# A change to a kernel

A Trainium2 kernel in Tile for eight cores. Each change is traced through the code before it is run; then its result is given, and at the end why.

## The inputs

From the reference program:

~~~python
D_MODEL = 1024
BATCH = 1
SEQ = 1024
DEPTH = 1
CHUNK = 64
Q_BLOCK = 128
A_HEADS = 8
A_HEAD_DIM = 64
B_Q_HEADS = 16
B_KV_HEADS = 2
B_GROUP = B_Q_HEADS // B_KV_HEADS
B_HEAD_DIM = 64
WINDOW = 128
WINDOW_CHUNKS = WINDOW // CHUNK
NUM_BUCKETS = 32
MAX_DISTANCE = 128
TOTAL_HEADS = A_HEADS + B_Q_HEADS
D_FF = 4 * D_MODEL
DEEPNORM_ALPHA = (2 * DEPTH) ** 0.25
DEEPNORM_BETA = (8 * DEPTH) ** -0.25
LN_EPS = 1e-5
NEG_INF = -1e30
A_QK_WIDTH = A_HEADS * 2 * A_HEAD_DIM
A_V_WIDTH = A_HEADS * 2 * A_HEAD_DIM
B_Q_WIDTH = B_Q_HEADS * B_HEAD_DIM
B_KV_WIDTH = B_KV_HEADS * B_HEAD_DIM
IN_WIDTH = 2 * A_QK_WIDTH + A_V_WIDTH + B_Q_WIDTH + 2 * B_KV_WIDTH + 2 * D_MODEL
kernel_name = 'hybrid_diffattn_swa_sink_gated_deepnorm'
_drawn_inputs = setup_float32
def setup_float32(seed: int = 0) -> dict:
    key = jax.random.key(0)
    ks = jax.random.split(key, 24)
    nrm = jax.random.normal
    f_in = D_MODEL ** -0.5
    col_scale = jnp.concatenate([
        jnp.ones((2 * A_QK_WIDTH,)), jnp.full((A_V_WIDTH,), DEEPNORM_BETA),
        jnp.ones((B_Q_WIDTH + B_KV_WIDTH,)), jnp.full((B_KV_WIDTH,), DEEPNORM_BETA),
        jnp.ones((2 * D_MODEL,))]) * f_in
    return {
        'x': nrm(ks[0], (BATCH, SEQ, D_MODEL)),
        'ln_in_g': 1.0 + 0.02 * nrm(ks[1], (D_MODEL,)),
        'ln_in_b': 0.02 * nrm(ks[2], (D_MODEL,)),
        'rel_bias': 0.5 * nrm(ks[3], (NUM_BUCKETS, TOTAL_HEADS)),
        'w_in': nrm(ks[4], (DEPTH, D_MODEL, IN_WIDTH)) * col_scale,
        'lambda_q1': 0.1 * nrm(ks[5], (DEPTH, A_HEAD_DIM)),
        'lambda_k1': 0.1 * nrm(ks[6], (DEPTH, A_HEAD_DIM)),
        'lambda_q2': 0.1 * nrm(ks[7], (DEPTH, A_HEAD_DIM)),
        'lambda_k2': 0.1 * nrm(ks[8], (DEPTH, A_HEAD_DIM)),
        'subln_g': 1.0 + 0.02 * nrm(ks[9], (DEPTH, 2 * A_HEAD_DIM)),
        'sinks': 0.5 * nrm(ks[10], (DEPTH, B_Q_HEADS)),
        'w_branch_a': nrm(ks[11], (DEPTH, A_V_WIDTH, D_MODEL)) * (DEEPNORM_BETA * A_V_WIDTH ** -0.5),
        'w_branch_b': nrm(ks[12], (DEPTH, B_Q_WIDTH, D_MODEL)) * (DEEPNORM_BETA * B_Q_WIDTH ** -0.5),
        'w_out': nrm(ks[13], (DEPTH, D_MODEL, D_MODEL)) * (DEEPNORM_BETA * f_in),
        'ln1_g': 1.0 + 0.02 * nrm(ks[14], (DEPTH, D_MODEL)),
        'ln1_b': 0.02 * nrm(ks[15], (DEPTH, D_MODEL)),
        'w_ff1': nrm(ks[16], (DEPTH, D_MODEL, D_FF)) * (DEEPNORM_BETA * f_in),
        'w_ff2': nrm(ks[17], (DEPTH, D_FF, D_MODEL)) * (DEEPNORM_BETA * D_FF ** -0.5),
        'ln2_g': 1.0 + 0.02 * nrm(ks[18], (DEPTH, D_MODEL)),
        'ln2_b': 0.02 * nrm(ks[19], (DEPTH, D_MODEL)),
    }
def setup_float32(seed=0):
    import zlib
    import numpy as np
    out = dict(_drawn_inputs(seed))
    spreads = {}
    factors = {'lambda_q1': 200.0,
     'lambda_k1': 5.041,
     'lambda_q2': 7.362,
     'lambda_k2': 8.0,
     'subln_g': 26.971,
     'sinks': 200.0,
     'w_branch_b': 14.882,
     'ln1_g': 7.881,
     'ln1_b': 7.885,
     'ln2_g': 24.738,
     'ln2_b': 24.024}
    for name, (base, spread) in spreads.items():
        noise = np.random.default_rng([zlib.crc32(name.encode()), seed]).standard_normal(out[name].shape)
        drawn = base * np.exp(spread * noise) if base else spread * noise
        out[name] = __import__('jax').numpy.asarray(drawn.astype(out[name].dtype))
    for name, factor in factors.items():
        out[name] = (out[name] * factor).astype(out[name].dtype)
    return out
def setup_inputs():
    return {k: jnp.asarray(v).astype(jnp.bfloat16) for k, v in setup_float32(0).items()}
~~~

## The kernel

This version passes the check below. Lines that stand in the diff are not repeated here, as marked.

~~~python
import math
import numpy as np
import concourse.bass as bass
import concourse.tile as tile
from concourse import mybir
F32 = mybir.dt.float32
BF16 = mybir.dt.bfloat16
ACT = mybir.ActivationFunctionType
ALU = mybir.AluOpType
AX = mybir.AxisListType
ALPHA = 2.0 ** 0.25
EPS = 1e-5
NEG = -1e30
GROUPS = [list(range(8))]
def input_shard_spec():
    return {}
def _onehots():
    starts = [0, 1, 2, 3, 4, 5, 6, 7, 8, 12, 16, 23, 32, 46, 64, 91]
    oh = np.zeros((32, 768), np.float32)
    for t in range(384):
        d = t - 255
        n = abs(d)
        b = max(i for i in range(16) if starts[i] <= n)
        if d > 0:
            b += 16
        oh[b, t] = 1.0
        oh[b, 384 + t] += 1.0
        oh[15, 384 + t] -= 1.0
    return oh
def kernel(tc, ins, outs):
    nc = tc.nc
    x = ins["x"][0]
    w_in = ins["w_in"][0]
    out = outs[0][0]
    pid = nc.sync.partition_id()
    kvh = pid // 4
    from contextlib import ExitStack
    with ExitStack() as es:
# ... lines 39 to 46 stand in the diff
        dr = es.enter_context(tc.tile_pool(name="dr", bufs=1, space=bass.MemoryType.DRAM))
        ident = const.tile([128, 128], BF16, name="ident")
        nc.gpsimd.memset(ident[:], 1.0)
        nc.gpsimd.affine_select(out=ident[:], in_=ident[:], compare_op=ALU.is_equal, fill=0.0, base=0, pattern=[[-1, 128]], channel_multiplier=1)
        jrev = const.tile([128, 128], BF16, name="jrev")
        nc.gpsimd.memset(jrev[:], 1.0)
# ... lines 53 to 79 stand in the diff
        load_wq(KB, kvh * 64 + 4096, 64)
# ... lines 81 to 135 stand in the diff
        nc.tensor.matmul(vecp2[:], tbl[:, 0:1], oh[:, 384:768], start=True, stop=True)
        vec = const.tile([3, 384], BF16, name="vec")
        vecA = const.tile([1, 384], BF16, name="vecA")
# ... lines 139 to 193 stand in the diff
            nc.vector.tensor_scalar(rs[:], s2[:], 1.0 / 1024, EPS, ALU.mult, ALU.add)
            nc.gpsimd.tensor_tensor(rs[:], rs[:], epst[:, 0:1], ALU.pow)
            nc.vector.tensor_scalar(dst, src, nm[:], rs[:], ALU.add, ALU.mult)
        hT = sb.tile([128, 8, 1024], BF16, name="hT", tag="big")
        qaT = sb.tile([128, 1024], BF16, name="qaT", tag="s_qaT")
        kaT = sb.tile([128, 1024], BF16, name="kaT", tag="s_kaT")
        qbT = sb.tile([128, 1024], BF16, name="qbT", tag="s_qbT")
        kbT = sb.tile([128, 1024], BF16, name="kbT", tag="s_kbT")
        va = sb.tile([128, 8, 128], BF16, name="va", tag="s_va")
        vb = sb.tile([128, 8, 65], BF16, name="vb", tag="s_vb")
        nc.gpsimd.memset(vb[:, :, 64:65], 1.0)
        cnt = [0]
        def evac_aff(dst, src, scale, bias_):
            cnt[0] += 1
            if cnt[0] % 2:
                nc.scalar.activation(dst, src, ACT.Identity, bias=bias_, scale=scale)
            else:
                nc.vector.tensor_scalar(dst, src, scale, bias_, ALU.mult, ALU.add)
        def evac(dst, src):
            cnt[0] += 1
            if cnt[0] % 2:
                nc.scalar.copy(dst, src)
            else:
                nc.vector.tensor_copy(dst, src)
# ... lines 218 to 224 stand in the diff
                    nc.tensor.transpose(tp[:, t * 128:(t + 1) * 128], xts[half * 4 + t][:, k * 128:(k + 1) * 128], ident[:])
                evac_aff(hT[:, k, half * 512:(half + 1) * 512], tp[:], gb[:, k:k + 1], gb[:, 8 + k:9 + k])
        def proj_T(half, items):
            cs = slice(half * 512, half * 512 + 512)
            for dst, off, sc in items:
                p = ps.tile([128, 512], F32, name="mm", tag="mm")
                for k in range(8):
                    nc.tensor.matmul(p[:], wq[:, k, off:off + 128], hT[:, k, cs], start=(k == 0), stop=(k == 7))
                if sc:
                    nc.scalar.mul(dst[:, cs], p[:], sc)
                else:
                    nc.vector.tensor_copy(dst[:, cs], p[:])
        def proj_V(half):
            for t in range(4):
                tt = half * 4 + t
                p = ps.tile([128, 512], F32, name="mm", tag="mm")
                for k in range(8):
                    nc.tensor.matmul(p[:, 0:192], hT[:, k, tt * 128:(tt + 1) * 128], wq[:, k, VA:VA + 192], start=(k == 0), stop=(k == 7))
                nc.scalar.copy(va[:, tt, :], p[:, 0:128])
# ... lines 244 to 274 stand in the diff
            nc.vector.reciprocal(r[:], sums[:])
            c = st.tile([128, 1], F32, name="c")
            nc.vector.scalar_tensor_tensor(c[:], r[:, 1:2], nlam[:], sums[:, 0:1], ALU.mult, ALU.mult)
            at = wk.tile([128, 1024], BF16, name="at", bufs=2)
            nc.vector.scalar_tensor_tensor(at[:, 0:nk], P[1][:, 0:nk], c[:], P[0][:, 0:nk], ALU.mult, ALU.add)
            tp = ps.tile([128, 1024], BF16, name="tp", tag="tp")
            for j in range(i + 1):
                nc.tensor.transpose(tp[:, j * 128:(j + 1) * 128], at[:, j * 128:(j + 1) * 128], ident[:])
            aT = wk.tile([128, 1024], BF16, name="aT", bufs=2)
            nc.scalar.copy(aT[:, 0:nk], tp[:, 0:nk])
            o = ps.tile([128, 512], F32, name="mm", tag="mm")
            for j in range(i + 1):
                nc.tensor.matmul(o[:, 0:128], aT[:, j * 128:(j + 1) * 128], va[:, j, :], start=(j == 0), stop=(j == i))
            sq = wk.tile([128, 128], BF16, name="sq")
            ss = st.tile([128, 1], F32, name="ss")
            nc.scalar.activation(sq[:], o[:, 0:128], ACT.Square, scale=r[:, 0:1], accum_out=ss[:])
            rr = st.tile([128, 1], F32, name="rr")
            nc.gpsimd.tensor_scalar(rr[:], ss[:], 1.0 / 128, EPS, ALU.mult, ALU.add)
            nc.gpsimd.tensor_tensor(rr[:], rr[:], epst[:, 0:1], ALU.pow)
            nc.gpsimd.tensor_mul(rr[:], rr[:], r[:, 0:1])
            y = wk.tile([128, 128], BF16, name="y")
# ... lines 296 to 311 stand in the diff
                nc.vector.tensor_reduce(mx[:, :, 0:1], S[:, :, 0:1, 128:256], axis=AX.X, op=ALU.max, negate=True)
                nc.vector.tensor_reduce(mx[:, :, 1:2], S[:, :, 1:2, :], axis=AX.X, op=ALU.max, negate=True)
            else:
                nc.vector.tensor_reduce(mx[:], S[:], axis=AX.X, op=ALU.max, negate=True)
            nm = st.tile([128, 2, 2], F32, name="nmb")
            es_ = st.tile([128, 2, 2], F32, name="esb")
# ... lines 318 to 324 stand in the diff
                for b in range(2):
                    o = 128 if (first and b == 0) else 0
                    nc.scalar.activation(pt[:, h, b, o:256], S[:, h, b, o:256], ACT.Exp, bias=nm[:, h, b:b + 1])
                    for kk in range(o // 128, 2):
                        q = len(blocks)
                        nc.tensor.transpose(tp[:, q * 128:(q + 1) * 128], pt[:, h, b, kk * 128:(kk + 1) * 128], ident[:])
                        blocks.append((h, b, kk))
            aT = wk.tile([128, 1024], BF16, name="aT", bufs=2)
            nn = len(blocks) * 128
            nc.vector.tensor_copy(aT[:, 0:nn], tp[:, 0:nn])
            o = ps.tile([128, 2, 2, 65], F32, name="ob", tag="mm")
            for q, (h, b, kk) in enumerate(blocks):
                i = pr * 2 + b
                nc.tensor.matmul(o[:, h, b, :], aT[:, q * 128:(q + 1) * 128], vb[:, i - 1 + kk, :], start=(kk == 0 or (first and b == 0)), stop=(kk == 1))
            den = st.tile([128, 2, 2], F32, name="den")
            nc.vector.tensor_tensor(den[:], o[:, :, :, 64], es_[:], ALU.add)
            nc.vector.reciprocal(den[:], den[:])
            yb = wk.tile([128, 2, 2, 64], BF16, name="yb")
            yp = ps.tile([128, 2, 128], BF16, name="ybp", tag="tp")
            for h in range(2):
# ... lines 345 to 386 stand in the diff
                nc.tensor.transpose(tp[:, k, :], src[:, k * 128:(k + 1) * 128], ident[:])
                if goff is not None:
                    evac_aff(dst[:, k, :], tp[:, k, :], gb[:, goff + k:goff + k + 1], gb[:, goff + 8 + k:goff + 9 + k])
            if goff is None:
# ... lines 391 to 400 stand in the diff
                    nc.tensor.matmul(acc[:, d * 128:(d + 1) * 128], w[k // 4][:, c0:c0 + 128], get(k), start=(k == 0), stop=(k == 7))
                if d % 4 == 3:
                    sl = slice((d - 3) * 128, (d + 1) * 128)
# ... lines 404 to 428 stand in the diff
            for f in range(4):
                for k in range(8):
                    nc.tensor.matmul(p[:, f * 128:(f + 1) * 128], wf1[j][:, k * 512 + f * 128:k * 512 + (f + 1) * 128], h1T[:, k, :], start=(k == 0), stop=(k == 7))
            rl = wk.tile([128, 512], BF16, name="rl", tag="aT", bufs=2)
# ... lines 433 to 453 stand in the diff
~~~

## The check

Each version is built for the chip and then run in the instruction-level simulator with its race detector on. The run must end, and the outputs must be finite and agree with the reference within bounds. A version can fail by a data race, a semaphore race, a deadlock, NaN or inf, wrong values, a read of memory that it has not written, or a refusal by the build. The simulator fills memory that was never written with NaN and refuses most reads of bytes that still belong to an earlier tile. Tile gives a tile its slot at its first write; tiles of one tag take their slots in the order in which the code first writes them, while other ready work may be reordered; a deadlock over slots is found when the kernel is built.

## Change 1, to the kernel above

~~~diff
--- before.py
+++ after.py
@@ -39,8 +39,8 @@
         es.enter_context(nc.allow_non_contiguous_dma(reason="small vectors"))
         const = es.enter_context(tc.tile_pool(name="const", bufs=1))
         sb = es.enter_context(tc.tile_pool(name="sb", bufs=1))
-        wp = es.enter_context(tc.tile_pool(name="wp", bufs=10))
-        xp = es.enter_context(tc.tile_pool(name="xp", bufs=3))
+        wp = es.enter_context(tc.tile_pool(name="wp", bufs=12))
+        xp = es.enter_context(tc.tile_pool(name="xp", bufs=8))
         st = es.enter_context(tc.tile_pool(name="st", bufs=4))
         wk = es.enter_context(tc.tile_pool(name="wk", bufs=2))
         ps = es.enter_context(tc.tile_pool(name="ps", bufs=2, space=bass.MemoryType.PSUM))
@@ -53,27 +53,41 @@
         nc.gpsimd.affine_select(out=jrev[:], in_=jrev[:], compare_op=ALU.is_equal, fill=0.0, base=-127, pattern=[[1, 128]], channel_multiplier=1)
         epst = const.tile([128, 2], F32, name="epst")
         nc.gpsimd.memset(epst[:], -0.5)
-        xts = []
+        xts, xpair = [], []
+        paced = []
+        def pdma(out, in_, depth):
+            d = nc.sync.dma_start(out=out, in_=in_)
+            if len(paced) >= depth:
+                tc.add_manual_dep(d.ins, paced[-depth].ins.name, mybir.DependencyInfo(mybir.DependencyClass.Sync, mybir.DependencyReason.DATA), reason="pace")
+            paced.append(d)
+            return d
+        tbl = const.tile([32, 3], BF16, name="tbl")
+        nc.sync.dma_start(out=tbl[:, 0:1], in_=ins["rel_bias"][:, bass.ds(pid, 1)])
+        nc.sync.dma_start(out=tbl[:, 1:3], in_=ins["rel_bias"][:, bass.ds(pid * 2 + 8, 2)])
+        oh_d = nc.inline_tensor(_onehots(), name="oh_const")
+        oh = const.tile([32, 768], BF16, name="oh")
+        nc.gpsimd.dma_start(out=oh[:], in_=oh_d[:])
         def load_x(t):
-            xt = xp.tile([128, 1024], BF16, name="xt", bufs=9)
-            src = x[t * 128:(t + 1) * 128, :] if t < 8 else x[bass.ds(pid * 128, 128), :]
-            nc.sync.dma_start(out=xt[:], in_=src)
-            return xt
+            if t % 2 == 0:
+                xpair.append(xp.tile([128, 2, 1024], BF16, name="xt", tag="xt", bufs=4))
+            xt = xpair[-1][:, t % 2, :]
+            pdma(xt, x[t * 128:(t + 1) * 128, :], 4)
+            xts.append(xt)
         for t in range(4):
-            xts.append(load_x(t))
+            load_x(t)
         gbrow = const.tile([32, 128], BF16, name="gbrow")
         for j, nm in enumerate(["ln_in_g", "ln_in_b", "ln1_g", "ln1_b"]):
             v = ins[nm] if j < 2 else ins[nm][0]
-            nc.scalar.dma_start(out=gbrow[j * 8:(j + 1) * 8, :], in_=v.rearrange("(k p) -> k p", p=128))
+            nc.gpsimd.dma_start(out=gbrow[j * 8:(j + 1) * 8, :], in_=v.rearrange("(k p) -> k p", p=128))
         wq = sb.tile([128, 8, 960], BF16, name="wq", tag="wqu")
         w_in_k = w_in.rearrange("(k p) n -> p k n", p=128)
         QA, KA, QB, KB, VA, VB, GA, GB = 0, 128, 256, 384, 512, 640, 704, 832
         def load_wq(off, src, n=128):
-            nc.sync.dma_start(out=wq[:, :, off:off + n], in_=w_in_k[:, :, bass.ds(src, n)])
+            pdma(wq[:, :, off:off + n], w_in_k[:, :, bass.ds(src, n)], 3)
         load_wq(QA, pid * 128)
+        for t in range(4, 8):
+            load_x(t)
         load_wq(KA, pid * 128 + 1024)
-        for t in range(4, 8):
-            xts.append(load_x(t))
         load_wq(VA, pid * 128 + 2048)
         load_wq(VB, kvh * 64 + 4224, 64)
         load_wq(QB, pid * 128 + 3072)
@@ -81,55 +95,31 @@
         load_wq(KB + 64, kvh * 64 + 4096, 64)
         load_wq(GA, pid * 128 + 4352)
         load_wq(GB, pid * 128 + 5376)
-        oh_d = nc.inline_tensor(_onehots(), name="oh_const")
-        oh = const.tile([32, 768], BF16, name="oh")
-        nc.gpsimd.dma_start(out=oh[:], in_=oh_d[:])
-        tbl = const.tile([32, 3], BF16, name="tbl")
-        nc.sync.dma_start(out=tbl[:, 0:1], in_=ins["rel_bias"][:, bass.ds(pid, 1)])
-        nc.sync.dma_start(out=tbl[:, 1:3], in_=ins["rel_bias"][:, bass.ds(pid * 2 + 8, 2)])
         sink = const.tile([128, 2], BF16, name="sink")
         nc.sync.dma_start(out=sink[:], in_=ins["sinks"][0:1, bass.ds(pid * 2, 2)].to_broadcast([128, 2]))
         lamv = const.tile([128, 4, 64], BF16, name="lamv")
-        for j, nm in enumerate(["lambda_q1", "lambda_k1", "lambda_q2", "lambda_k2"]):
-            nc.scalar.dma_start(out=lamv[:, j, :], in_=ins[nm][0:1, :].to_broadcast([128, 64]))
         subg = const.tile([128, 1], BF16, name="subg")
-        nc.scalar.dma_start(out=subg[:], in_=ins["subln_g"][0:1, :].rearrange("o p -> p o"))
-        xts.append(load_x(8))
         bc = {}
-        for nm in ["ln_in_g", "ln_in_b", "ln1_g", "ln1_b", "ln2_g", "ln2_b"]:
+        def load_bc(nm):
             bc[nm] = const.tile([128, 1024], BF16, name="bc_" + nm)
-        def load_bc(nm):
-            v = ins[nm][:].rearrange("(o n) -> o n", o=1) if nm.startswith("ln_in") else ins[nm][0:1, :]
-            nc.sync.dma_start(out=bc[nm][:], in_=v.to_broadcast([128, 1024]))
+            pdma(bc[nm][:], ins[nm][0:1, :].to_broadcast([128, 1024]), 2)
         def wtile():
             return wp.tile([128, 4096], BF16, name="w")
-        ring = []
-        def ring_dma(out, in_):
-            d = nc.sync.dma_start(out=out, in_=in_)
-            if len(ring) >= 2:
-                tc.add_manual_dep(d.ins, ring[-2].ins.name, mybir.DependencyInfo(mybir.DependencyClass.Sync, mybir.DependencyReason.DATA), reason="pace")
-            ring.append(d)
         def load_rows(nm, j):
             w = wtile()
-            ring_dma(out=w[:].rearrange("p (k n) -> p k n", k=4), in_=ins[nm][0][j * 512:(j + 1) * 512, :].rearrange("(k p) n -> p k n", p=128))
+            pdma(w[:].rearrange("p (k n) -> p k n", k=4), ins[nm][0][j * 512:(j + 1) * 512, :].rearrange("(k p) n -> p k n", p=128), 2)
             return w
         wba = [load_rows("w_branch_a", j) for j in range(2)]
         wbb = [load_rows("w_branch_b", j) for j in range(2)]
-        load_bc("ln_in_g"); load_bc("ln_in_b")
         wout = [load_rows("w_out", j) for j in range(2)]
-        load_bc("ln1_g"); load_bc("ln1_b")
+        load_bc("ln2_g"); load_bc("ln2_b")
         wf1 = []
         w_ff1_k = ins["w_ff1"][0].rearrange("(k p) n -> p k n", p=128)
         for j in range(8):
             w = wtile()
-            ring_dma(out=w[:].rearrange("p (k n) -> p k n", k=8), in_=w_ff1_k[:, :, j * 512:(j + 1) * 512])
+            pdma(w[:].rearrange("p (k n) -> p k n", k=8), w_ff1_k[:, :, j * 512:(j + 1) * 512], 2)
             wf1.append(w)
-        load_bc("ln2_g"); load_bc("ln2_b")
         wf2 = [load_rows("w_ff2", j) for j in range(8)]
-        gbp = ps.tile([128, 32], BF16, name="gbp", tag="tp")
-        nc.tensor.transpose(gbp[:], gbrow[:], ident[:32, :32])
-        gb = const.tile([128, 32], F32, name="gb")
-        nc.vector.tensor_copy(gb[:], gbp[:])
         vecp = ps.tile([3, 384], F32, name="vecp", tag="mm")
         nc.tensor.matmul(vecp[:], tbl[:], oh[:, 0:384], start=True, stop=True)
         vecp2 = ps.tile([1, 384], F32, name="vecp2", tag="mm")
@@ -139,55 +129,64 @@
         nc.vector.tensor_copy(vec[:], vecp[:])
         nc.vector.tensor_copy(vecA[:], vecp2[:])
         vd = dr.tile([4, 384], BF16, name="vd")
-        nc.gpsimd.dma_start(out=vd[0:3, :], in_=vec[:])
-        nc.gpsimd.dma_start(out=vd[3:4, :], in_=vecA[:])
+        nc.scalar.dma_start(out=vd[0:3, :], in_=vec[:])
+        nc.scalar.dma_start(out=vd[3:4, :], in_=vecA[:])
         bias = const.tile([128, 3, 256], BF16, name="bias")
         for j, row in enumerate([3, 1, 2]):
             base = vd[row:row + 1, 0:1]
             ap = bass.AP(tensor=base.tensor, offset=base.offset, ap=[[1, 128], [1, 256]])
-            nc.gpsimd.dma_start(out=bias[:, j, :], in_=ap)
+            nc.scalar.dma_start(out=bias[:, j, :], in_=ap)
         nc.gpsimd.memset(bias[64:128, 0, 192:256], NEG)
         for j in (1, 2):
             nc.gpsimd.memset(bias[64:128, j, 0:64], NEG)
             nc.gpsimd.memset(bias[64:128, j, 192:256], NEG)
             nc.gpsimd.memset(bias[0:64, j, 0:128], NEG)
-        lp = const.tile([128, 2, 64], F32, name="lp")
-        lv = lamv[:].rearrange("p (a b) d -> p a b d", b=2)
-        nc.gpsimd.tensor_mul(lp[:], lv[:, :, 0, :], lv[:, :, 1, :])
-        ls = const.tile([128, 2], F32, name="ls")
-        nc.vector.reduce_sum(ls[:], lp[:], axis=AX.X)
-        le = const.tile([128, 2], F32, name="le")
-        nc.scalar.activation(le[:], ls[:], ACT.Exp)
-        nlam = const.tile([128, 1], F32, name="nlam")
-        nc.vector.tensor_sub(nlam[:], le[:, 1:2], le[:, 0:1])
-        nc.vector.tensor_scalar_add(nlam[:], nlam[:], -0.2)
-        sg = const.tile([128, 1], F32, name="sg")
-        nc.vector.tensor_scalar_mul(sg[:], subg[:], 0.8)
-        sink4 = const.tile([128, 2, 2], F32, name="sink4")
-        nsink4 = const.tile([128, 2, 2], F32, name="nsink4")
-        for b in range(2):
-            nc.gpsimd.tensor_copy(sink4[:, :, b], sink[:])
-        nc.gpsimd.tensor_scalar_mul(nsink4[:], sink4[:], -1.0)
-        def ln_stats(src, name):
+        gbp = ps.tile([128, 32], BF16, name="gbp", tag="tp")
+        nc.tensor.transpose(gbp[:], gbrow[:], ident[:32, :32])
+        gb = const.tile([128, 32], F32, name="gb")
+        nc.vector.tensor_copy(gb[:], gbp[:])
+        def late_smalls():
+            for j, nm in enumerate(["lambda_q1", "lambda_k1", "lambda_q2", "lambda_k2"]):
+                nc.gpsimd.dma_start(out=lamv[:, j, :], in_=ins[nm][0:1, :].to_broadcast([128, 64]))
+            nc.gpsimd.dma_start(out=subg[:], in_=ins["subln_g"][0:1, :].rearrange("o p -> p o"))
+            lp = const.tile([128, 2, 64], F32, name="lp")
+            lv = lamv[:].rearrange("p (a b) d -> p a b d", b=2)
+            nc.gpsimd.tensor_mul(lp[:], lv[:, :, 0, :], lv[:, :, 1, :])
+            ls = const.tile([128, 2], F32, name="ls")
+            nc.vector.reduce_sum(ls[:], lp[:], axis=AX.X)
+            le = const.tile([128, 2], F32, name="le")
+            nc.scalar.activation(le[:], ls[:], ACT.Exp)
+            nlam = const.tile([128, 1], F32, name="nlam")
+            nc.vector.tensor_sub(nlam[:], le[:, 1:2], le[:, 0:1])
+            nc.vector.tensor_scalar_add(nlam[:], nlam[:], -0.2)
+            sg = const.tile([128, 1], F32, name="sg")
+            nc.vector.tensor_scalar_mul(sg[:], subg[:], 0.8)
+            sink4 = const.tile([128, 2, 2], F32, name="sink4")
+            nsink4 = const.tile([128, 2, 2], F32, name="nsink4")
+            for b in range(2):
+                nc.gpsimd.tensor_copy(sink4[:, :, b], sink[:])
+            nc.gpsimd.tensor_scalar_mul(nsink4[:], sink4[:], -1.0)
+            return nlam, sg, sink4, nsink4
+        def ln_stats(src, eps=EPS):
             s = st.tile([128, 2, 6], F32, name="bst")
             for h in range(2):
                 nc.vector.bn_stats(s[:, h, :], src[:, h * 512:(h + 1) * 512])
             mv = st.tile([128, 2], F32, name="mv")
             nc.vector.bn_aggr(mv[:], s[:].rearrange("p a b -> p (a b)"))
             rs = st.tile([128, 1], F32, name="rs")
-            nc.vector.tensor_scalar_add(rs[:], mv[:, 1:2], EPS)
+            nc.vector.tensor_scalar_add(rs[:], mv[:, 1:2], eps)
             nc.gpsimd.tensor_tensor(rs[:], rs[:], epst[:, 0:1], ALU.pow)
             return mv, rs
-        def ln_norm(src, dst):
-            mv, rs = ln_stats(src, "x")
+        def ln_norm(src, dst, eps=EPS):
+            mv, rs = ln_stats(src, eps)
             nc.vector.tensor_scalar(dst, src, mv[:, 0:1], rs[:], ALU.subtract, ALU.mult)
         def ln_norm_act(src, dst):
-            junk = wk.tile([128, 1024], BF16, name="junk", tag="P", bufs=4)
+            junk = wk.tile([128, 1024], BF16, name="junk", tag="P", bufs=6)
             s1 = st.tile([128, 1], F32, name="s1")
             nc.scalar.activation(junk[:], src, ACT.Identity, accum_out=s1[:])
             nm = st.tile([128, 1], F32, name="nm1")
             nc.vector.tensor_scalar_mul(nm[:], s1[:], -1.0 / 1024)
-            junk2 = wk.tile([128, 1024], BF16, name="junk2", tag="P", bufs=4)
+            junk2 = wk.tile([128, 1024], BF16, name="junk2", tag="P", bufs=6)
             s2 = st.tile([128, 1], F32, name="s2")
             nc.scalar.activation(junk2[:], src, ACT.Square, bias=nm[:], accum_out=s2[:])
             rs = st.tile([128, 1], F32, name="rs")
@@ -218,7 +217,8 @@
         def ln_half(half):
             for t in range(4):
                 xt = xts[half * 4 + t]
-                (ln_norm_act if t in (1, 3) else ln_norm)(xt[:], xt[:])
+                (ln_norm_act if t in (1, 3) else ln_norm)(xt, xt)
+        def tr_half(half):
             for k in range(8):
                 tp = ps.tile([128, 512], BF16, name="tp", tag="tp")
                 for t in range(4):
@@ -244,31 +244,40 @@
                 nc.scalar.copy(vb[:, tt, 0:64], p[:, 128:192])
         def gates(half):
             cs = slice(half * 512, half * 512 + 512)
-            for g, off in ((1, GA), (2, GB)):
+            for g, off in ((0, GA), (1, GB)):
                 p = ps.tile([128, 512], F32, name="mm", tag="mm")
                 for k in range(8):
                     nc.tensor.matmul(p[:], wq[:, k, off:off + 128], hT[:, k, cs], start=(k == 0), stop=(k == 7))
                 nc.scalar.activation(e2s[:, half * 4:half * 4 + 4, g, :], p[:].rearrange("p (s t) -> p s t", s=4), ACT.Tanh, scale=0.5)
-        yaT = sb.tile([128, 1024], BF16, name="yaT")
-        e2s = sb.tile([128, 8, 3, 128], BF16, name="e2s")
+        e1s = sb.tile([128, 8, 2, 128], BF16, name="e1s")
+        e2s = sb.tile([128, 8, 2, 128], BF16, name="e2s")
         def attn_a(i):
             nk = (i + 1) * 128
             lo = max(0, (i - 1) * 128)
-            S = [ps.tile([128, 1024], F32, name="S", tag="S") for _ in range(2)]
+            if nk <= 512:
+                S2 = ps.tile([128, 2, 512], F32, name="S", tag="S")
+                S = [S2[:, 0, :], S2[:, 1, :]]
+            else:
+                S = [ps.tile([128, 1024], F32, name="S", tag="S")[:] for _ in range(2)]
             P = []
             sums = st.tile([128, 2], F32, name="sums")
             nm = st.tile([128, 2], F32, name="nm")
+            for b0 in range(0, nk, 512):
+                b1 = min(nk, b0 + 512)
+                c0, c1 = max(lo, b0), b1
+                hasb = c1 > c0
+                for m in range(2):
+                    nc.tensor.matmul(S[m][:, b0:b1], qaT[m * 64:m * 64 + 64, i * 128:(i + 1) * 128], kaT[m * 64:m * 64 + 64, b0:b1], start=True, stop=not hasb)
+                if hasb:
+                    o = c0 - (i - 1) * 128
+                    for m in range(2):
+                        nc.tensor.matmul(S[m][:, c0:c1], jrev[:], bias[:, 0, o:o + c1 - c0], start=False, stop=True)
+            if nk <= 512:
+                nc.vector.tensor_reduce(nm[:], S2[:, :, 0:nk], axis=AX.X, op=ALU.max, negate=True)
             for m in range(2):
-                for b0 in range(0, nk, 512):
-                    b1 = min(nk, b0 + 512)
-                    c0, c1 = max(lo, b0), b1
-                    hasb = c1 > c0
-                    nc.tensor.matmul(S[m][:, b0:b1], qaT[m * 64:m * 64 + 64, i * 128:(i + 1) * 128], kaT[m * 64:m * 64 + 64, b0:b1], start=True, stop=not hasb)
-                    if hasb:
-                        o = c0 - (i - 1) * 128
-                        nc.tensor.matmul(S[m][:, c0:c1], jrev[:], bias[:, 0, o:o + c1 - c0], start=False, stop=True)
-                nc.vector.tensor_reduce(nm[:, m:m + 1], S[m][:, 0:nk], axis=AX.X, op=ALU.max, negate=True)
-                pt = wk.tile([128, 1024], BF16, name="P", bufs=4)
+                if nk > 512:
+                    nc.vector.tensor_reduce(nm[:, m:m + 1], S[m][:, 0:nk], axis=AX.X, op=ALU.max, negate=True)
+                pt = wk.tile([128, 1024], BF16, name="P", bufs=6)
                 nc.scalar.activation(pt[:, 0:nk], S[m][:, 0:nk], ACT.Exp, bias=nm[:, m:m + 1], accum_out=sums[:, m:m + 1])
                 P.append(pt)
             r = st.tile([128, 2], F32, name="r")
@@ -296,16 +305,17 @@
             nc.vector.tensor_scalar_mul(y[:], o[:, 0:128], rr[:])
             yp = ps.tile([128, 128], BF16, name="yp", tag="tp")
             nc.tensor.transpose(yp[:], y[:], ident[:])
-            nc.vector.tensor_scalar_mul(yaT[:, i * 128:(i + 1) * 128], yp[:], sg[:])
+            nc.vector.tensor_scalar_mul(e1s[:, i, 0, :], yp[:], sg[:])
         def attn_b(pr):
             S = ps.tile([128, 2, 2, 256], F32, name="Sb", tag="S")
             first = pr == 0
-            for h in range(2):
-                for b in range(2):
-                    i = pr * 2 + b
-                    o = 128 if i == 0 else 0
-                    k0 = (i - 1) * 128 + o
+            for b in range(2):
+                i = pr * 2 + b
+                o = 128 if i == 0 else 0
+                k0 = (i - 1) * 128 + o
+                for h in range(2):
                     nc.tensor.matmul(S[:, h, b, o:256], jrev[:], bias[:, 1 + h, o:256], start=True, stop=False)
+                for h in range(2):
                     nc.tensor.matmul(S[:, h, b, o:256], qbT[h * 64:h * 64 + 64, i * 128:(i + 1) * 128], kbT[h * 64:h * 64 + 64, k0:(i + 1) * 128], start=False, stop=True)
             mx = st.tile([128, 2, 2], F32, name="mx")
             if first:
@@ -318,7 +328,7 @@
             nc.vector.tensor_tensor(nm[:], mx[:], nsink4[:], ALU.min)
             nc.gpsimd.tensor_add(es_[:], nm[:], sink4[:])
             nc.scalar.activation(es_[:], es_[:], ACT.Exp)
-            pt = wk.tile([128, 2, 2, 256], BF16, name="Pb", tag="P", bufs=4)
+            pt = wk.tile([128, 2, 2, 256], BF16, name="Pb", tag="P", bufs=6)
             tp = ps.tile([128, 1024], BF16, name="tp", tag="tp")
             blocks = []
             for h in range(2):
@@ -345,42 +355,45 @@
                 nc.vector.tensor_tensor(yb[:, :, h, :], o[:, h, :, 0:64], den[:, h, :].unsqueeze(2).to_broadcast([128, 2, 64]), ALU.mult)
             for b in range(2):
                 nc.tensor.transpose(yp[:, b, :], yb[:, b, :, :].rearrange("p h d -> p (h d)"), ident[:])
-            nc.scalar.copy(e2s[:, pr * 2:pr * 2 + 2, 0, :], yp[:])
+            nc.scalar.copy(e1s[:, pr * 2:pr * 2 + 2, 1, :], yp[:])
         A_IT = [(qaT, QA, 0.125), (kaT, KA, None)]
         B_IT = [(qbT, QB, 0.125), (kbT, KB, None)]
-        yaR = sb.tile([128, 8, 128], BF16, name="yaR")
-        e2r = sb.tile([128, 8, 3, 128], BF16, name="e2r")
-        def a2a(dst, src, dst_t):
-            with tc.collective(replica_groups=GROUPS, shared_outs=[dst_t[:]], sems=1) as cc:
-                (recv,) = cc.sems
-                cc.remote_dma_broadcast_einops(dst, src, remote_sem=recv, rearrange="R p (S t) -> S p R t")
-                cc.wait_inc(recv, 16, acquire=[dst_t[:]])
+        e1r = xp.tile([128, 8, 2, 128], BF16, name="e1r", tag="xt", bufs=4)
+        e2r = xp.tile([128, 8, 2, 128], BF16, name="e2r", tag="xt", bufs=4)
         ln_half(0)
+        tr_half(0)
         proj_T(0, A_IT)
         proj_V(0)
-        for i in range(4):
-            attn_a(i)
+        ln_half(1)
+        tr_half(1)
+        nlam, sg, sink4, nsink4 = late_smalls()
+        attn_a(0)
         proj_T(0, B_IT)
+        attn_a(1)
         attn_b(0)
+        attn_a(2)
+        proj_T(1, A_IT)
+        attn_a(3)
+        proj_V(1)
         attn_b(1)
-        ln_half(1)
-        proj_T(1, A_IT)
-        proj_V(1)
-        for i in range(4, 8):
-            attn_a(i)
-        a2a(yaR[:], yaT[:], yaR)
         proj_T(1, B_IT)
+        attn_a(4)
         attn_b(2)
+        attn_a(5)
         attn_b(3)
         gates(0)
+        attn_a(6)
         gates(1)
-        a2a(e2r[:].rearrange("p r a t -> p r (a t)"), e2s[:].rearrange("p s a t -> p (s a t)"), e2r)
-        xo = xts[8]
-        ln_norm(xo[:], xo[:])
-        h_own = sb.tile([128, 1024], BF16, name="h_own")
-        nc.gpsimd.tensor_mul(h_own[:], xo[:], bc["ln_in_g"][:])
-        nc.gpsimd.tensor_add(h_own[:], h_own[:], bc["ln_in_b"][:])
-        nc.gpsimd.tensor_scalar_mul(h_own[:], h_own[:], ALPHA)
+        attn_a(7)
+        hTo = sb.tile([128, 8, 128], BF16, name="hTo")
+        hTs = sb.tile([128, 8, 128], BF16, name="hTs")
+        nc.sync.dma_start(out=hTo[:], in_=hT[:, :, bass.ds(pid * 128, 128)])
+        nc.gpsimd.tensor_scalar_mul(hTs[:], hTo[:], 2.0 * ALPHA)
+        with tc.collective(replica_groups=GROUPS, shared_outs=[e1r[:], e2r[:]], sems=1) as cc:
+            (recv,) = cc.sems
+            for dst, src in ((e2r, e2s), (e1r, e1s)):
+                cc.remote_dma_broadcast_einops(dst[:].rearrange("p r a t -> p r (a t)"), src[:].rearrange("p s a t -> p (s a t)"), remote_sem=recv, rearrange="R p (S t) -> S p R t")
+            cc.wait_inc(recv, 32, acquire=[e1r[:], e2r[:]])
         def rows_T(src, dst, goff):
             tp = ps.tile([128, 8, 128], BF16, name="tpr", tag="tp")
             for k in range(8):
@@ -391,10 +404,10 @@
                 nc.scalar.copy(dst[:, 0:4, :], tp[:, 0:4, :])
                 nc.vector.tensor_copy(dst[:, 4:8, :], tp[:, 4:8, :])
         mT = sb.tile([128, 8, 128], BF16, name="mT", tag="s_qaT")
-        tA = sb.tile([128, 1024], F32, name="tA", tag="t", bufs=2)
+        tA = xp.tile([128, 1024], F32, name="tA", tag="xt", bufs=4)
         accA = ps.tile([128, 1024], F32, name="accA", tag="S")
         accB = ps.tile([128, 1024], F32, name="accB", tag="S")
-        for acc, get, w in ((accA, lambda k: yaR[:, k, :], wba), (accB, lambda k: e2r[:, k, 0, :], wbb)):
+        for acc, get, w in ((accA, lambda k: e1r[:, k, 0, :], wba), (accB, lambda k: e1r[:, k, 1, :], wbb)):
             for d in range(8):
                 for k in range(8):
                     c0 = (k % 4) * 1024 + d * 128
@@ -404,25 +417,24 @@
                     a3 = acc[:, sl].rearrange("p (d t) -> p d t", d=4)
                     tA3 = tA[:, sl].rearrange("p (d t) -> p d t", d=4)
                     if acc is accA:
-                        nc.vector.scalar_tensor_tensor(tA3, e2r[:, d - 3:d + 1, 1, :], 1.0, a3, ALU.add, ALU.mult)
+                        nc.vector.scalar_tensor_tensor(tA3, e2r[:, d - 3:d + 1, 0, :], 1.0, a3, ALU.add, ALU.mult)
                     else:
                         tB = wk.tile([128, 4, 128], F32, name="tB", tag="at", bufs=2)
-                        nc.vector.scalar_tensor_tensor(tB[:], e2r[:, d - 3:d + 1, 2, :], 1.0, a3, ALU.add, ALU.mult)
+                        nc.vector.scalar_tensor_tensor(tB[:], e2r[:, d - 3:d + 1, 1, :], 1.0, a3, ALU.add, ALU.mult)
                         nc.vector.tensor_add(mT[:, d - 3:d + 1, :], tB[:], tA3)
-        t1 = sb.tile([128, 1024], F32, name="t1", tag="t", bufs=2)
         acc = ps.tile([128, 1024], F32, name="acc", tag="S")
         for n in range(2):
             sl = slice(n * 512, (n + 1) * 512)
             for k in range(8):
-                nc.tensor.matmul(acc[:, sl], mT[:, k, :], wout[k // 4][:, (k % 4) * 1024 + n * 512:(k % 4) * 1024 + n * 512 + 512], start=(k == 0), stop=(k == 7))
-            nc.vector.scalar_tensor_tensor(t1[:, sl], acc[:, sl], 0.5, h_own[:, sl], ALU.mult, ALU.add)
+                nc.tensor.matmul(acc[:, sl], mT[:, k, :], wout[k // 4][:, (k % 4) * 1024 + n * 512:(k % 4) * 1024 + n * 512 + 512], start=(k == 0), stop=False)
+            for k in range(n * 4, n * 4 + 4):
+                nc.tensor.matmul(acc[:, k * 128:(k + 1) * 128], hTs[:, k, :], ident[:], start=False, stop=(k % 4 == 3))
         n1 = sb.tile([128, 1024], BF16, name="n1", tag="s_qbT")
-        ln_norm(t1[:], n1[:])
+        ln_norm(acc[:], n1[:], 4.0 * EPS)
         h1T = sb.tile([128, 8, 128], BF16, name="h1T", tag="s_kbT")
         rows_T(n1, h1T, 16)
-        h1 = sb.tile([128, 1024], BF16, name="h1", tag="s_va")
-        nc.gpsimd.tensor_mul(h1[:], n1[:], bc["ln1_g"][:])
-        nc.gpsimd.tensor_add(h1[:], h1[:], bc["ln1_b"][:])
+        h1s = sb.tile([128, 8, 128], BF16, name="h1s", tag="s_va")
+        nc.gpsimd.tensor_scalar_mul(h1s[:], h1T[:], ALPHA)
         uT = sb.tile([128, 32, 128], BF16, name="uT", tag="wqu")
         for j in range(8):
             p = ps.tile([128, 512], F32, name="mm", tag="mm")
@@ -433,21 +445,32 @@
             nc.scalar.activation(rl[:], p[:], ACT.Relu)
             nc.vector.scalar_tensor_tensor(uT[:, j * 4:(j + 1) * 4, :].rearrange("p a b -> p (a b)"), p[:], 0.0, rl[:], ALU.max, ALU.mult)
         acc = ps.tile([128, 1024], F32, name="acc", tag="S")
-        for f in range(32):
+        def ff2(f, n):
+            nc.tensor.matmul(acc[:, n * 512:(n + 1) * 512], uT[:, f, :], wf2[f // 4][:, (f % 4) * 1024 + n * 512:(f % 4) * 1024 + n * 512 + 512], start=(f == 0), stop=(f == 31))
+        for f in range(28):
             for n in range(2):
-                nc.tensor.matmul(acc[:, n * 512:(n + 1) * 512], uT[:, f, :], wf2[f // 4][:, (f % 4) * 1024 + n * 512:(f % 4) * 1024 + n * 512 + 512], start=(f == 0), stop=(f == 31))
-        t2 = sb.tile([128, 1024], F32, name="t2", tag="t", bufs=2)
+                ff2(f, n)
+            if f == 0:
+                for k in range(8):
+                    nc.tensor.matmul(acc[:, k * 128:(k + 1) * 128], h1s[:, k, :], ident[:], start=False, stop=False)
+        for n in range(2):
+            for f in range(28, 32):
+                ff2(f, n)
+        mv, rs = ln_stats(acc[:])
+        o1 = xp.tile([128, 1024], F32, name="o1", tag="xt", bufs=4)
+        obs, evs = [], []
         for n in range(2):
             sl = slice(n * 512, (n + 1) * 512)
-            nc.vector.scalar_tensor_tensor(t2[:, sl], h1[:, sl], ALPHA, acc[:, sl], ALU.mult, ALU.add)
-        mv, rs = ln_stats(t2[:], "o")
-        o1 = sb.tile([128, 1024], F32, name="o1", tag="t", bufs=2)
-        nc.vector.scalar_tensor_tensor(o1[:], t2[:], mv[:, 0:1], bc["ln2_g"][:], ALU.subtract, ALU.mult)
-        ob = sb.tile([128, 1024], BF16, name="ob16", tag="s_vb")
-        nc.vector.scalar_tensor_tensor(ob[:], o1[:], rs[:], bc["ln2_b"][:], ALU.mult, ALU.add)
-        every = sb.tile([128, 8, 1024], BF16, name="every", tag="big")
-        with tc.collective(replica_groups=GROUPS, shared_outs=[every[:]], sems=1) as cc:
-            (recv,) = cc.sems
-            cc.remote_dma_broadcast_einops(every[:], ob[:], remote_sem=recv, repeat="R p c -> S p R c")
-            cc.wait_inc(recv, 16, acquire=[every[:]])
-        nc.sync.dma_start(out=out.rearrange("(r p) f -> p r f", p=128), in_=every[:])
+            nc.vector.scalar_tensor_tensor(o1[:, sl], acc[:, sl], mv[:, 0:1], bc["ln2_g"][:, sl], ALU.subtract, ALU.mult)
+            ob = sb.tile([128, 512], BF16, name="ob%d" % n, tag=("s_vb", "s_qaT")[n])
+            nc.vector.scalar_tensor_tensor(ob[:], o1[:, sl], rs[:], bc["ln2_b"][:, sl], ALU.mult, ALU.add)
+            obs.append(ob)
+            evs.append(sb.tile([128, 8, 512], BF16, name="ev%d" % n, tag=("big", "wqu")[n]))
+        with tc.collective(replica_groups=GROUPS, shared_outs=[e[:] for e in evs], sems=2) as cc:
+            for n in range(2):
+                cc.remote_dma_broadcast_einops(evs[n][:], obs[n][:], remote_sem=cc.sems[n], repeat="R p c -> S p R c")
+            for n in range(2):
+                cc.wait_inc(cc.sems[n], 16, acquire=[evs[n][:]])
+        ov = out.rearrange("(r p) f -> p r f", p=128)
+        for n in range(2):
+            nc.sync.dma_start(out=ov[:, :, n * 512:(n + 1) * 512], in_=evs[n][:])
~~~

### Trace

1. Hunks in order.
- Pools: `wp` goes from 10 to 12 slots of 8192 B. `xp` default changes, with `xt` set to `bufs=4` of 4096 B.
- Loads: `pdma` paces by depth; x tiles are paired; small loads move to other queues; `load_x(8)` and four `bc` tiles go.
- Bias build: DMAs move from gpsimd to scalar; `gbp` moves later; lambda and sink work moves into `late_smalls`; `P` gets 6 slots.
- `ln_half` is split; gates use index 0 and 1; `e1s` replaces `yaT`.
- `attn_a` scores share one `S` tile for `nk <= 512`; `attn_b` matmuls are reordered; phases interleave.
- One collective with one semaphore and a wait of 32; `hTo`, `hTs`, `e1r`, `e2r`, `tA` and `o1` are new or move.
- Both residuals enter PSUM through `ident`; the output leaves in two halves with two semaphores.

2. Space. Per-partition changes: `wp` +16384, x 9·2048 to 4·4096 = −2048, `P` +4096, four `bc` tiles −8192, `yaT` −2048, `e2s` −2048, `e1s` +4096, `yaR` −2048, old `e2r` −6144, `h_own` −2048, tag `t` −8192, `hTo` and `hTs` +4096. The net is −4096, so the new layout is smaller than one that built. PSUM tags keep their sizes: `S2` is 2·512·4 = 4096 B, as `S` was.

3. Pacing. Do the manual dependencies form a cycle? Entries 0–3 are x0–x3 with none; QA at depth 3 waits for x1; x4 at depth 4 waits for x1; KA comes after x7. Every edge points to an earlier DMA, so none closes a loop.

4. Weight slots. Order is wba 0–1, wbb 2–3, wout 4–5, wf1 6–13, wf2 14–21. With 12 slots, wf1[6] takes wba0's slot, wf2[0] wbb0's, wf2[2] wout0's, wf2[4] wf1[0]'s, and wf2[7] (21) takes that of 9, wf1[3]. Each earlier holder is read by PE before the taker is needed.
Can `hTo`, a sync DMA written after these loads, stand behind wf2[2]? In written order wout0's last reads (n=1) follow the `hTs` matmuls of n=0, which need `hTo`; if PE kept that order, `hTo` behind wf2[2] on the queue would be a cycle. However wf2[2] is not schedulable before wout0's accessors and release, while `hTo` needs only `hT`. Other ready work may be reordered, so `hTo` goes first. wf1[6], which needs wba0's release, has no dependence on `hTo`.

5. `xt` slots. First writes: four pairs, then `e1r`/`e2r`, then `tA`, then `o1`. The receive buffers take two slots whose x rows were last read in `tr_half`; `tA` and `o1` take the other two. All are 4096 B: 8·2·128·2 and 1024·4. Four pairs fill four slots without waiting. `xts` entries are now access patterns, and `ln_norm(xt, xt)` matches.

6. Bias path. `vd` is written from `vec` and `vecA` and read through a hand-built pattern. Largest index in a row is 127+255 = 382, below 384. All stay on one queue, which gives no completion order, so dependency tracking must supply it through `base.tensor`, the `vd` tile's tensor. No dtype changes, so HWDGE is legal; the f32-to-bf16 load of `oh` stays on gpsimd.

7. `late_smalls` names. It returns `nlam, sg, sink4, nsink4`, bound in the enclosing function before `attn_a(0)`; the attention closures read those. `lamv` and `subg` are loaded inside, ahead of use, and `sink` earlier. `gb` is written before `tr_half(0)`.

8. `attn_a`. i=0: nk=128, lo=0, o=128, each map's scores in its own bank, bias added. i=3: nk=512, lo=256, bias on 256:512, o=0. i=4: two tiles; b0=0 gives c0=384, c1=512, o=0; b0=512 gives c0=512, c1=640, o=128. Does a start erase a live group? Each start covers a separate bank, since map 1 begins 2048 B on. The two row tiles (partitions 0–63 and 64–127) target different banks, which the Trainium skill's PSUM page requires for row tiles running together. The merged reduce over `[128,2,nk]` fills `nm[128,2]`, written before either exponential.

9. `attn_b`. Bank h holds both b regions. For b=0, jrev starts in both banks, then q·k adds; for b=1, jrev starts again and clears the bits of the bank, but b=0's sums are complete and their data stays. Correct.

10. Phase order. `attn_a(0..3)` and `attn_b(0..1)` need half 0 only; B half 0 precedes `attn_b(0)`. A and V of half 1 precede `attn_a(4)`; B of half 1 precedes `attn_b(2)`. `e1s` index 0 is filled for i=0..7, index 1 for pr=0..3, and `e2s` by both gates. Every byte sent is written.

11. Collective. `for dst, src in ((e2r, e2s), (e1r, e1s))` sends two broadcasts, each worth 16, and `wait_inc(recv, 32` needs both in full. An intermediate count releases nothing, so sharing one semaphore is harmless here. Both buffers are in `shared_outs` and `acquire`. Consumers index `e1r[:, k, 0, :]` for A, 1 for B, and `e2r` 0 and 1 for the gates, matching the writers.

12. First residual. `hTo` reads `hT[:, :, bass.ds(pid * 128, 128)]` with sync's own pid: columns 128·pid, this core's tokens. The ident matmul gives out[t,p] = hTs[p,k,t], so columns k·128+p receive 2α·h. The projection lacked its 0.5, so `acc` is twice the old sum, and `4.0 * EPS` makes the normalisation equal. Are bits set when they add? n=0's start set all 512 columns of bank 0 and k=0..3 add there; n=1 with k=4..7 in bank 1. Stop flags cover only the last 128 columns of each bank, but the PSUM page states `last_mm` has no observable effect on hardware, which leaves the simulator's view of them open.

13. Second residual. f=0 starts both banks, then eight `h1s` matmuls add α·h1; f=1..27 add for both n, then 28..31 per n, with no later start. `h1T` already carries ln1's gain and shift via `gb` 16 and 24. Extra rounding is one bf16 step on α·h1, small beside earlier bf16 steps. GpSimd reads `h1T` in SBUF, not PSUM.

14. Tail. bn_stats reads 512 columns of PSUM per half; `o1` has one PSUM input; its scalars start at partition 0. `ob0` (1024 B) fits `s_vb` (1040), `ob1` fits `s_qaT` after `mT`; `ev0` and `ev1` (8192 B) fit `big` and `wqu`. `hT`'s last reader is `hTo` or the gates; `uT`'s is ff2, before the stats. Each half has its own semaphore, wait 16, and the two stores cover columns 0–511 and 512–1023.

15. Weighing. No fault is found. The riskiest access is `hTo`, in queue order against the weight loads; step 4's slot readiness closes it. Next is remote writing into reused `xt` slots, closed by `shared_outs=[e1r[:], e2r[:]]`, whose internals are not printed. The forecast is a pass.

Verdict before the run: it passes the check (chance of passing: 82 in 100).

### Result

The version passed the check.

## Why change 1 passed

A near version was refused by the build:

~~~text
ValueError: Not enough space for pool "wk" with 22 kb per partition, max_allocated=0 in MemoryType.SB. There was 13 kb per partition left
Pool allocated at kernel.py:53
~~~

From that version to this one:

~~~diff
--- before.py
+++ after.py
@@ -54,5 +54,5 @@
         epst = const.tile([128, 2], F32, name="epst")
         nc.gpsimd.memset(epst[:], -0.5)
-        xts = []
+        xts, xpair = [], []
         paced = []
         def pdma(out, in_, depth):
@@ -69,6 +69,8 @@
         nc.gpsimd.dma_start(out=oh[:], in_=oh_d[:])
         def load_x(t):
-            xt = xp.tile([128, 1024], BF16, name="xt", bufs=8)
-            pdma(xt[:], x[t * 128:(t + 1) * 128, :], 4)
+            if t % 2 == 0:
+                xpair.append(xp.tile([128, 2, 1024], BF16, name="xt", tag="xt", bufs=4))
+            xt = xpair[-1][:, t % 2, :]
+            pdma(xt, x[t * 128:(t + 1) * 128, :], 4)
             xts.append(xt)
         for t in range(4):
@@ -216,5 +218,5 @@
             for t in range(4):
                 xt = xts[half * 4 + t]
-                (ln_norm_act if t in (1, 3) else ln_norm)(xt[:], xt[:])
+                (ln_norm_act if t in (1, 3) else ln_norm)(xt, xt)
         def tr_half(half):
             for k in range(8):
@@ -357,6 +359,6 @@
         A_IT = [(qaT, QA, 0.125), (kaT, KA, None)]
         B_IT = [(qbT, QB, 0.125), (kbT, KB, None)]
-        e1r = sb.tile([128, 8, 2, 128], BF16, name="e1r")
-        e2r = sb.tile([128, 8, 2, 128], BF16, name="e2r")
+        e1r = xp.tile([128, 8, 2, 128], BF16, name="e1r", tag="xt", bufs=4)
+        e2r = xp.tile([128, 8, 2, 128], BF16, name="e2r", tag="xt", bufs=4)
         ln_half(0)
         tr_half(0)
@@ -403,5 +405,5 @@
                 nc.vector.tensor_copy(dst[:, 4:8, :], tp[:, 4:8, :])
         mT = sb.tile([128, 8, 128], BF16, name="mT", tag="s_qaT")
-        tA = sb.tile([128, 1024], F32, name="tA", tag="t", bufs=2)
+        tA = xp.tile([128, 1024], F32, name="tA", tag="xt", bufs=4)
         accA = ps.tile([128, 1024], F32, name="accA", tag="S")
         accB = ps.tile([128, 1024], F32, name="accB", tag="S")
@@ -456,5 +458,5 @@
                 ff2(f, n)
         mv, rs = ln_stats(acc[:])
-        o1 = sb.tile([128, 1024], F32, name="o1", tag="t", bufs=2)
+        o1 = xp.tile([128, 1024], F32, name="o1", tag="xt", bufs=4)
         obs, evs = [], []
         for n in range(2):
~~~

The tightest place is SBUF space. The change adds two `wp` slots (16384 B) and two `P` slots (4096 B). The `wk` tiles then total 22528 B: `P` 6·2048, `at` and `aT` 4096 each, `sq` and `y` 512 each, `yb` 1024. That is the 22 kb of the message, against 13 kb left, so the near version was about 9 kb short.

There the x rows took eight slots of 2048 B, while `e1r` and `e2r` (4096 B each) and tag `t` (2·4096 B) stood in `sb`. Here `xt = xpair[-1][:, t % 2, :]` pairs the rows, so the ring is still 16384 B, but each slot is 4096 B. `e1r`, `e2r`, `tA` and `o1` fit those slots through `tag="xt", bufs=4`, and 16384 B leave `sb`. About 29 kb are then left for `wk`. The rule is the build's space check in the message.

The reuse is sound: the x rows are last read in `tr_half`. `wait_inc(recv, 32` executes nothing itself, but later reads of the acquired `e1r` and `e2r` wait for both broadcasts, 16 each.

On a chip. No chip run of this version is shown, and a pass in the simulator leaves that open.

The trace in hindsight. Step 2 decided it: the layout is smaller than one that built. Its figure is false: "The net is −4096" leaves out tag `s_vb`, which falls from 2048 B (old `ob16`) to 1040 B (`vb`), so the net is −5104 B before padding. The direction stands. Step 15 ranked `hTo` queue order as riskiest; the near run points to space instead. Step 4 rested on slot readiness and reordering in the builder, and step 15 on `shared_outs` internals that are not printed. The build settles step 4's doubt; the pass settles step 15's, and step 6's doubt about `vd` tracking, for the simulator only.

To carry over. When a change adds slots to one SBUF pool, total every pool in bytes, taking each tag at its largest tile, and check that tiles moved into a shared tag fit its slots and come after the last read of the earlier holders.
